# A change to a kernel

A Trainium2 kernel in Tile for eight cores. Each change is traced through the code before it is run; then its result is given, and at the end why.

## The inputs

From the reference program:

~~~python
D_MODEL = 1024
BATCH = 1
SEQ = 256
DEPTH = 1
MEM_LEN = 256
EPS = 1e-6
NEG_INF = -1e30
BIG = 1e30
GLA_HEADS = 4
GLA_DK = 64
GLA_DV = 128
GLA_RANK = 16
GLA_TAU = 16.0
GLA_CHUNK = 64
NSA_HEADS = 8
NSA_KV_GROUPS = 2
NSA_HPG = NSA_HEADS // NSA_KV_GROUPS
NSA_DH = 64
CMP_BLOCK = 32
CMP_STRIDE = 16
CMP_HIDDEN = 128
SLC_BLOCK = 64
SLC_TOPK = 16
WINDOW = 512
Q_BLOCK = 128
REL_BUCKETS = 32
REL_MAX_DIST = 2048
XA_HEADS = 4
XA_DH = D_MODEL // XA_HEADS
PEER_HEADS = 8
PEER_NKEYS = 128
PEER_EXPERTS = PEER_NKEYS * PEER_NKEYS
PEER_TOPK = 16
PEER_DKEY = 128
PEER_TOKEN_CHUNK = 128
IN_SIZES = (GLA_HEADS * GLA_DK, GLA_HEADS * GLA_DK, GLA_HEADS * GLA_DV, GLA_HEADS * GLA_DV, GLA_RANK,
            NSA_HEADS * NSA_DH,
            NSA_KV_GROUPS * NSA_DH, NSA_KV_GROUPS * NSA_DH,
            NSA_KV_GROUPS * NSA_DH, NSA_KV_GROUPS * NSA_DH,
            NSA_KV_GROUPS * NSA_DH, NSA_KV_GROUPS * NSA_DH,
            NSA_HEADS * 3)
IN_COLS = sum(IN_SIZES)
~~~

The reference program's inputs, by name, type and shape, before any split over the cores:

~~~text
x: bfloat16 [1, 256, 1024]
mem: bfloat16 [1, 256, 1024]
rel_bias: bfloat16 [32, 8]
norm_mix: bfloat16 [1, 1024]
w_in: bfloat16 [1, 1024, 2856]
gla_gate_w2: bfloat16 [1, 16, 256]
gla_gate_b: bfloat16 [1, 256]
gla_out_norm: bfloat16 [1, 128]
cmp_pos_k: bfloat16 [1, 32, 64]
cmp_pos_v: bfloat16 [1, 32, 64]
cmp_k_w1: bfloat16 [1, 2048, 128]
cmp_k_w2: bfloat16 [1, 128, 64]
cmp_v_w1: bfloat16 [1, 2048, 128]
cmp_v_w2: bfloat16 [1, 128, 64]
w_out: bfloat16 [1, 1024, 1024]
norm_xattn: bfloat16 [1, 1024]
norm_mem: bfloat16 [1, 1024]
xa_wq: bfloat16 [1, 1024, 1024]
xa_wk: bfloat16 [1, 1024, 1024]
xa_wv: bfloat16 [1, 1024, 1024]
xa_wo: bfloat16 [1, 1024, 1024]
norm_ffn: bfloat16 [1, 1024]
peer_wq: bfloat16 [1, 1024, 1024]
peer_subkeys: bfloat16 [1, 8, 2, 128, 64]
peer_down: bfloat16 [1, 16384, 1024]
peer_up: bfloat16 [1, 16384, 1024]
norm_final: bfloat16 [1024]
~~~

## The kernel

This version passes the check below. Parts that the changes do not touch are left out, as marked.

~~~python
import math
import numpy as np
import concourse.bass as bass
from concourse import mybir
F32 = mybir.dt.float32
F16 = mybir.dt.float16
BF16 = mybir.dt.bfloat16
U8 = mybir.dt.uint8
U32 = mybir.dt.uint32
ALU = mybir.AluOpType
ACT = mybir.ActivationFunctionType
AX = mybir.AxisListType
GROUPS = [list(range(8))]
SHARD = ("core_a", "core_b", "hbm")
def input_shard_spec():
    return {
        "xa_wk": (None, None, SHARD),
        "xa_wv": (None, None, SHARD),
        "peer_down": (None, SHARD, None),
        "peer_up": (None, SHARD, None),
    }
def _buckets(n):
    n = np.maximum(n, 0)
    nf = np.maximum(n, 1).astype(np.float32)
    ratio = np.log(nf / np.float32(16)) / np.float32(math.log(128.0))
    large = np.minimum(16 + (ratio * np.float32(16)).astype(np.int32), 31)
    return np.where(n < 16, n, large)
def _constants():
    eye = np.eye(128)
# ... lines 30 to 52 left out
    masks = np.repeat((sidx[:, None, None] <= sidx[None, None, :]), 2, axis=1).astype(np.uint8)
    raw = lambda a: np.ascontiguousarray(a).view(np.uint8).reshape(a.shape[0], -1)
    blob_a = np.concatenate([raw(f16[:, 0:128]), raw(bf[:, 0:256]), raw(f32)], axis=1)
    blob_b = np.concatenate([raw(bf[:, 256:]), masks.reshape(128, -1)], axis=1)
    return blob_a, blob_b, oh
def kernel(tc, ins, outs, debug=None):
    nc = tc.nc
# ... lines 60 to 64 left out
    rdram = nc.dram_tensor("r_bounce", [1, 512], BF16)
    pid = nc.sync.partition_id()
    gpid = nc.gpsimd.partition_id()
    gdma = nc.gpsimd.dma_start
# ... lines 69 to 77 left out
    ):
        def ps(dt=F32):
            n = 512 if dt == F32 else 1024
            return psp.tile([128, n], dt, name="bank", tag="bank")
        def dump(name, ap, shape):
            if debug is not None:
                d = nc.dram_tensor("dbg_" + name, shape, ap.dtype)
                nc.sync.dma_start(out=d[:], in_=ap)
        _flip = [0]
        def evac(out_ap, in_ap):
            _flip[0] ^= 1
            if _flip[0]:
                nc.vector.tensor_copy(out=out_ap, in_=in_ap)
            else:
                nc.scalar.copy(out=out_ap, in_=in_ap)
        def after(inst, prior):
            tc.add_manual_dep(inst.ins, prior.ins.name,
                              mybir.DependencyInfo(mybir.DependencyClass.Sync, mybir.DependencyReason.DATA), reason="load order")
        def follow(inst, prior):
            tc.add_manual_dep(inst.ins, prior.ins.name,
                              mybir.DependencyInfo(mybir.DependencyClass.NoSync, mybir.DependencyReason.DATA), reason="engine order")
        _last = []
        def dma(out, in_):
            d = nc.sync.dma_start(out=out, in_=in_)
            if _last:
                follow(d, _last[-1])
            _last.append(d)
            return d
        ka = cst.tile([128, 256 + 512 + 580], U8, name="ka")
        kb = cst.tile([128, 384 + 256], U8, name="kb")
        oh = cst.tile([33, 512], BF16, name="oh")
        grow = cst.tile([16, 128], BF16, name="grow")
        x_sb = sh.tile([128, 2, 1024], BF16, name="x_sb", offset=26944)
        xr = ins["x"][0].rearrange("(t p) d -> p t d", p=128)
        gains = ("norm_xattn", "norm_ffn")
        def gain_row(q, n):
            q(out=grow[8 * n:8 * n + 8, :], in_=ins[gains[n]][0].rearrange("(k p) -> k p", p=128))
        dma(out=x_sb[:, 0, :], in_=xr[:, 0, :])
        nc.scalar.dma_start(out=x_sb[:, 1, :], in_=xr[:, 1, :])
        g0row = cst.tile([8, 128], BF16, name="g0row")
# ... lines 118 to 120 left out
        relc = cst.tile([33, 1], BF16, name="relc")
# ... lines 122 to 125 left out
        gmem = cst.tile([128, 8], BF16, name="gmem")
# ... lines 127 to 137 left out
        eps = cst.tile([128, 1], F32, name="eps")
        nc.vector.memset(eps[:], 1e-6)
        w_in = ins["w_in"][0].rearrange("(k p) c -> p k c", p=128)
        wt = sh.tile([128, 8, 464], BF16, name="wt", offset=0)
        wn = sh.tile([128, 8, 323], BF16, name="wn", offset=9472)
# ... lines 143 to 148 left out
        def seg(dst, off):
            dma(out=dst, in_=w_in[:, :, bass.ds(off, dst.shape[2])])
        def seg2(dst, src, i):
            for s_ in range(src.shape[2]):
                dma(out=dst[:, :, s_, :], in_=src[:, :, s_, bass.ds(i, 1), :].squeeze(2))
        two = lambda a: a.rearrange("p k (s c) -> p k s c", s=2)
        seg2(two(wt[:, :, 0:128]), wqk, pid // 2)
        dma(out=wt[:, :, 320:336], in_=w_in[:, :, 1536:1552])
# ... lines 157 to 166 left out
        gw2 = cst.tile([16, 64], BF16, name="gw2")
        gdma(out=gw2[:], in_=ins["gla_gate_w2"][0][:, bass.ds(ghd64, 64)])
        gb = cst.tile([64, 1], BF16, name="gb")
        gdma(out=gb[:], in_=ins["gla_gate_b"][0][bass.ds(ghd64, 64)].unsqueeze(1))
        prow = cst.tile([16, 256], BF16, name="prow")
        gdma(out=prow[0:8, :], in_=ins["cmp_pos_k"][0].rearrange("(m l) d -> m (l d)", l=4))
        gdma(out=prow[8:16, :], in_=ins["cmp_pos_v"][0].rearrange("(m l) d -> m (l d)", l=4))
        gon = cst.tile([128, 64], BF16, name="gon")
        gdma(out=gon[:], in_=ins["gla_out_norm"][0][bass.ds(gown * 64, 64)].partition_broadcast(128))
        gdma(out=kb[:], in_=t_b[:, :])
        cw2 = cst.tile([128, 2, 64], BF16, name="cw2")
        for n, nm in enumerate(("k", "v")):
            gdma(out=cw2[:, n], in_=ins[f"cmp_{nm}_w2"][0])
        skn = wk.tile([128, 1024], BF16, name="skn")
        dn = ins["peer_down"][0].rearrange("(i p) d -> p i d", p=128)
        dstage = {}
        def down_load(b):
            dst = stg.tile([128, 2, 1024], BF16, name="dst")
            dstage[b] = dst
            return dma(out=dst[:], in_=dn[:, 2 * b:2 * b + 2])
        wo2 = wts.tile([128, 1024], BF16, name="wo2", offset=0)
        xwq = wts.tile([128, 8, 1024], BF16, name="xwq", offset=16384)
        xwqr = ins["xa_wq"][0].rearrange("(k p) c -> p k c", p=128)
        downT = wts.tile([128, 8, 16, 128], BF16, name="downT", offset=32768)
        ups = [wts.tile([128, 8, 1024], BF16, name="up%d" % n, offset=16384 * n) for n in range(2)]
        upr = ins["peer_up"][0].rearrange("(i p) d -> p i d", p=128)
        def load_up(prior):
            for b in range(4):
                d = dma(out=ups[b // 2][:, 4 * (b % 2):4 * (b % 2) + 4], in_=upr[:, 4 * b:4 * b + 4])
                after(d, prior)
        iotax = cst.tile([128, 128, 8], BF16, name="iotax")
        nc.gpsimd.tensor_copy(out=iotax[:], in_=iota.unsqueeze(2).to_broadcast([128, 128, 8]))
        iotak = cst.tile([128, 16, 16], BF16, name="iotak")
        nc.gpsimd.tensor_copy(out=iotak[:], in_=iota16.unsqueeze(2).to_broadcast([128, 16, 16]))
        def rstd_from(ms, out_ap, scale=1.0):
            l = tmp.tile([128, 2], F32, name="lnt")
            n = ms.shape[1]
            nc.scalar.activation(l[:, 0:n], ms, ACT.Ln, bias=eps[:], scale=scale)
            return nc.scalar.activation(out_ap, l[:, 0:n], ACT.Exp, scale=-0.5)
        def norm_T(src, gi, dst, interleaved=False, behind=None, behind2=None):
            ss = tmp.tile([128, 2], F32, name="ss2")
            junk = sh.tile([128, 1024], F32, name="junk", offset=49248)
# ... lines 209 to 212 left out
            rs = tmp.tile([128, 2], F32, name="rs2")
            rstd_from(ss[:], rs[:], 1.0 / 1024)
            hn = sh.tile([128, 2, 1024], F16, name="hn", offset=53344)
# ... lines 216 to 234 left out
        warm = wk.tile([128, 512], BF16, name="warm", tag="bT")
# ... lines 236 to 239 left out
        g0T = cst.tile([128, 8], F32, name="g0T")
        gT = cst.tile([128, 3, 8], F32, name="gT")
        pg = ps(BF16)
        nc.tensor.transpose(pg[:, 0:8], g0row[:], idb[0:8, 0:8])
        nc.vector.tensor_copy(out=g0T[:], in_=pg[:, 0:8])
        hnT = sh.tile([128, 8, 256], F16, name="hnT", offset=35136)
        norm_T(x_sb, g0T, hnT)
        pr = ps()
        nc.tensor.matmul(pr[0:1, :], lhsT=relc[:], rhs=oh[:], start=True, stop=True)
        rrow = cst.tile([1, 512], BF16, name="rrow")
        rrow_op = nc.scalar.copy(out=rrow[:], in_=pr[0:1, :])
        dma(out=rdram[:, :], in_=rrow[:])
        hank = cst.tile([128, 384], BF16, name="hank")
        hsrc = bass.AP(tensor=rdram[:, :].tensor, offset=0, ap=[[1, 128], [1, 384]])
        cw1 = sh.tile([128, 2, 8, 2, 128], BF16, name="cw1", offset=14656)
        for n, nm in enumerate(("k", "v")):
            dma(out=cw1[:, n], in_=ins[f"cmp_{nm}_w1"][0].rearrange("(m p t) h -> p m t h", p=128, t=2))
            if n == 0:
                dma(out=hank[:], in_=hsrc)
        mem_sb = sh.tile([128, 2, 1024], BF16, name="mem_sb", offset=31040)
        dma(out=mem_sb[:], in_=ins["mem"][0].rearrange("(t p) d -> p t d", p=128))
        wkv = sh.tile([128, 2, 8, 128], BF16, name="wkv", offset=35136)
        dma(out=wkv[:, 0], in_=ins["xa_wk"][0].rearrange("(p k) c -> p k c", k=8))
        dma(out=wkv[:, 1], in_=ins["xa_wv"][0].rearrange("(p k) c -> p k c", k=8))
        dma(out=skn[:], in_=ins["peer_subkeys"][0].rearrange("h f (a b) d -> (h f a) (b d)", b=16))
        for h in range(2):
            dma(out=wo2[64 * h:64 * h + 64, :], in_=ins["w_out"][0][bass.ds(pid * 64 + 512 * h, 64), :])
        for b in range(3):
            down_load(b)
        dma(out=xwq[:], in_=xwqr)
        xwo = sh.tile([128, 8, 1024], BF16, name="xwo", offset=0)
        xwor = ins["xa_wo"][0].rearrange("(k p) c -> p k c", p=128)
        def late_constants():
            pg = ps(BF16)
            nc.tensor.transpose(pg[:, 0:16], grow[:], idb[0:16, 0:16])
            for two in range(2):
                nc.tensor.transpose(pg[:, 32 + 16 * two:48 + 16 * two], prow[:, two:256:2], idb[0:16, 0:16])
            nc.vector.tensor_copy(out=gT[:, 0:2], in_=pg[:, 0:16].rearrange("p (a b) -> p a b", a=2))
            nc.gpsimd.tensor_copy(out=gT[:, 2], in_=gmem[:])
            posT = cst.tile([128, 2, 2, 8], F16, name="posT")
            nc.vector.tensor_copy(out=posT[:], in_=pg[:, 32:64].rearrange("p (a b c) -> p a b c", a=2, b=2))
            return posT
        def projT(c0, c1):
            p = ps()
            for k in range(8):
                nc.tensor.matmul(p[0:c1 - c0, 0:256], lhsT=wt[:, k, c0:c1], rhs=hnT[:, k, :], start=(k == 0), stop=(k == 7))
            return p
        p = projT(256, 336)
        glrT = wk.tile([16, 256], F16, name="glrT", tag="glrT")
        nc.vector.tensor_copy(out=glrT[:], in_=p[64:80, 0:256])
        kwT = wk.tile([64, 256], F16, name="kwT", tag="kwT")
        nc.scalar.copy(out=kwT[:], in_=p[0:64, 0:256])
        p = projT(0, 128)
        qk = sh.tile([64, 2, 256], F32, name="qk", offset=47200)
# ... lines 294 to 297 left out
        gbf = cst.tile([64, 1], F32, name="gbf")
        follow(nc.scalar.copy(out=gbf[:], in_=gb[:]), rrow_op)
        az = tmp.tile([64, 256], F32, name="az", bufs=1)
        nc.scalar.activation(az[:], p[0:64, 0:256], ACT.Abs, bias=gbf[:])
        zz = wk.tile([64, 256], F32, name="zz", tag="zz")
# ... lines 303 to 306 left out
        bT = wk.tile([64, 256], F32, name="bT", tag="bT")
        ones = cst.tile([64, 256], F32, name="ones")
# ... lines 309 to 311 left out
        nqT = wk.tile([64, 256], F16, name="nqT", tag="nqT")
        nc.scalar.mul(nqT[:], p[0:64, 0:256], 0.125)
        ksT = wk.tile([64, 256], F16, name="ksT", tag="ksT")
        nc.vector.tensor_copy(out=ksT[:], in_=p[64:128, 0:256])
        at = wk.tile([128, 3, 128], F16, name="at")
        nc.gpsimd.memset(at[:], 0.0)
        HALF = (128, 64, 32)
        fr = tmp.tile([64, 3, 256], F32, name="fr", bufs=1)
        for n, L in enumerate(HALF):
            hv = lambda a: a.rearrange("p (b h l) -> p b h l", h=2, l=L)
            for h in range(2):
                nc.gpsimd.tensor_copy(out=hv(fr[:, n])[:, :, h], in_=hv(qk[:, 1 - h])[:, :, h])
        posT = late_constants()
        win = [[wk.tile([128, 8, 16], F16, name="win%d%d" % (n, two)) for two in range(2)] for n in range(2)]
# ... lines 326 to 330 left out
        for n in range(2):
            for two in range(2):
                nc.gpsimd.tensor_copy(out=win[n][two][:, :, 15:16], in_=posT[:, two, n, :].unsqueeze(2))
                for g in range(4):
                    base = p[64 * two + 32 * n:64 * two + 32 * n + 32, g:g + 1]
# ... lines 336 to 339 left out
                    else:
                        nc.scalar.copy(out=o, in_=src)
        zn = sh.tile([128, 2, 323], F32, name="zn", offset=43328)
        v16 = sh.tile([128, 2, 320], F16, name="v16", offset=45920)
        for t in range(2):
            p = ps()
            for k in range(8):
                nc.tensor.matmul(p[:, 0:323], lhsT=hnT[:, k, 128 * t:128 * t + 128], rhs=wn[:, k, :], start=(k == 0), stop=(k == 7))
            nc.scalar.copy(out=zn[:, t, :], in_=p[:, 0:323])
            nc.vector.tensor_copy(out=v16[:, t, :], in_=p[:, 0:320])
        gates = wk.tile([128, 2, 3], F32, name="gates")
# ... lines 351 to 354 left out
        o_sb = wk.tile([128, 2, 128], F16, name="o_sb")
        kinds = ((kwT, 256, 2), (ksT, 192, 1))
        lall = wk.tile([128, 2, 3], F32, name="lall")
        pes = []
        for t in range(2):
# ... lines 360 to 366 left out
            nm = tmp.tile([128, 2], F32, name="nm")
            nc.vector.tensor_reduce(out=nm[:], in_=pS[:].rearrange("p (a b) -> p a b", a=2)[:, :, 0:nk], axis=AX.X, op=ALU.max, negate=True)
            pe = tmp.tile([128, 2, 256], F16, name="pe")
# ... lines 370 to 377 left out
        ca = tmp.tile([128, 2, 16], F32, name="ca")
        nc.vector.tensor_copy(out=ca[:], in_=p[:, 0:32].rearrange("p (a b) -> p a b", a=2))
        xx = tmp.tile([128, 2, 15], F32, name="cxx")
        nc.vector.tensor_tensor(out=xx[:], in0=ca[:, :, 0:15], in1=ca[:, :, 15:16].to_broadcast([128, 2, 15]), op=ALU.add)
        u = tmp.tile([128, 2, 15], F32, name="cu")
        nc.vector.tensor_tensor(out=u[:], in0=xx[:], in1=xx[:], op=ALU.mult)
# ... lines 384 to 388 left out
        cg = tmp.tile([128, 2, 15], F16, name="cg")
# ... lines 390 to 392 left out
        kcT = wk.tile([64, 15], F16, name="kcT")
# ... lines 394 to 396 left out
        vcm = wk.tile([15, 64], F16, name="vcm")
        nc.scalar.copy(out=vcm[:], in_=p[0:15, 0:64])
        pC = ps()
        for t in range(2):
# ... lines 401 to 404 left out
        nmc = tmp.tile([128, 2], F32, name="nmc")
        nc.vector.tensor_reduce(out=nmc[:], in_=pC[:, 0:32].rearrange("p (a b) -> p a b", a=2)[:, :, 0:15], axis=AX.X, op=ALU.max, negate=True)
        pc = tmp.tile([128, 2, 16], F16, name="pc")
        for t in range(2):
            nc.scalar.activation(pc[:, t, 0:15], pC[:, 16 * t:16 * t + 15], ACT.Exp, bias=nmc[:, t:t + 1], accum_out=lall[:, t, 0:1])
        gl = wk.tile([128, 2, 3], F32, name="gl")
# ... lines 411 to 415 left out
        ptc = tmp.tile([15, 256], F16, name="ptc", bufs=1)
        nc.scalar.copy(out=ptc[:], in_=pT[0:15, 0:256])
        d3 = tmp.tile([64, 3, 256], F32, name="d3", bufs=1)
        def centred(eng, out, blk, refpos):
            bv = bT[:].rearrange("p (n b) -> p n b", b=blk)
            eng.tensor_tensor(out=out.rearrange("p (n b) -> p n b", b=blk), in0=bv,
                              in1=bv[:, :, refpos:refpos + 1].to_broadcast([64, 256 // blk, blk]), op=ALU.subtract)
        dd = tmp.tile([64, 256], F32, name="dd", bufs=1)
        ed = tmp.tile([64, 2, 256], F32, name="ed", bufs=1)
        centred(nc.gpsimd, dd[:], 32, 16)
        for n, L in enumerate(HALF):
            nb = 128 // L
            hv = lambda a_: a_.rearrange("p (b h l) -> p b h l", h=2, l=L)
            bv, dv = hv(bT[:]), hv(d3[:, n])
            ref = bv[:, :, 0, L - 1:L].to_broadcast([64, nb, L])
            nc.vector.tensor_tensor(out=dv[:, :, 0], in0=ref, in1=bv[:, :, 0], op=ALU.subtract)
            nc.vector.tensor_tensor(out=dv[:, :, 1], in0=bv[:, :, 1], in1=ref, op=ALU.subtract)
# ... lines 433 to 439 left out
        nc.tensor.matmul(p[:, 0:128], lhsT=fr[:, 0, 0:128], rhs=fr[:, 0, 128:256], start=True, stop=True)
        nc.scalar.copy(out=at[:, 2, :], in_=p[:, 0:128])
        p = ps()
        zrow = cst.tile([1, 256], F16, name="zrow")
        nc.gpsimd.memset(zrow[:], 0.0)
        nc.tensor.matmul(p[:, 0:256], lhsT=zrow[:, 0:128], rhs=zrow[:], start=True, stop=False, skip_group_check=True)
        def block(s0, t0, L, lhs, rhs, tile):
            o = 128 * tile
            nc.tensor.matmul(p[s0:s0 + L, o + t0:o + t0 + L], lhsT=lhs[:, o + s0:o + s0 + L], rhs=rhs[:, o + t0:o + t0 + L],
                             start=False, stop=True, skip_group_check=True)
# ... lines 450 to 458 left out
        xq = wk.tile([128, 256], BF16, name="xq")
# ... lines 460 to 464 left out
        gf = cst.tile([128, 256], BF16, name="gf")
        gff = cst.tile([128, 256], BF16, name="gff")
# ... lines 467 to 470 left out
        def allgather(dst, src, pat, **kw):
            with tc.collective(replica_groups=GROUPS, shared_outs=[dst], sems=1, **kw) as cc:
                inc = cc.remote_dma_broadcast_einops(dst, src, remote_sem=cc.sems[0], repeat=pat)
                cc.wait_inc(cc.sems[0], inc, acquire=[dst])
        def alltoall(dst, src, pat):
            with tc.collective(replica_groups=GROUPS, shared_outs=[dst], sems=1) as cc:
                inc = cc.remote_dma_broadcast_einops(dst, src, remote_sem=cc.sems[0], rearrange=pat)
                cc.wait_inc(cc.sems[0], inc, acquire=[dst])
        memT = sh.tile([128, 8, 256], F16, name="memT", offset=39232)
        norm_T(mem_sb, gT[:, 2, :], memT, interleaved=True, behind=d3x)
        kvs = wk.tile([128, 512], F16, name="kvs")
# ... lines 482 to 491 left out
        kvall = wk.tile([128, 8, 512], F16, name="kvall")
        allgather(kvall[:], kvs[:], "R p f -> S p R f", stream="kv")
        ptss = []
        for t in range(2):
# ... lines 496 to 500 left out
            pts = tmp.tile([128, 2, 2, 128], F16, name="pts")
            nc.vector.tensor_copy(out=pts[:, :, 0:t + 1, :], in_=pT[:, 0:512].rearrange("p (a b c) -> p a b c", a=2, b=2)[:, :, 0:t + 1, :])
            ptss.append(pts)
        silu = wk.tile([128, 2, 64], F32, name="silu")
# ... lines 505 to 511 left out
        for t in range(2):
# ... lines 513 to 516 left out
            ss = tmp.tile([128, 1], F32, name="gss")
            jk = tmp.tile([128, 128], F32, name="gjk", bufs=1)
            nc.scalar.activation(jk[:].rearrange("p (a b) -> p a b", a=2), p[:, 0:256].rearrange("p (a b) -> p a b", a=2)[:, :, 0:64], ACT.Square, accum_out=ss[:])
            rs = tmp.tile([128, 1], F32, name="grs")
            gsq = rstd_from(ss[:], rs[:], 1.0 / 128)
            nc.vector.scalar_tensor_tensor(out=o_sb[:, t, 0:64], in0=p[:, 0:64], scalar=rs[:], in1=silu[:, t, :], op0=ALU.mult, op1=ALU.mult)
        for t in range(2):
# ... lines 524 to 530 left out
            acc = tmp.tile([128, 64], F32, name="nacc")
            nc.vector.tensor_scalar(out=acc[:], in0=pO[:, 0:64], scalar1=gl[:, t, 2:3], scalar2=None, op0=ALU.mult)
            nc.vector.scalar_tensor_tensor(out=acc[:], in0=pO[:, 64:128], scalar=gl[:, t, 1:2], in1=acc[:], op0=ALU.mult, op1=ALU.add)
            nc.vector.scalar_tensor_tensor(out=o_sb[:, t, 64:128], in0=pO[:, 128:192], scalar=gl[:, t, 0:1], in1=acc[:], op0=ALU.mult, op1=ALU.add)
        pT = ps(F16)
        for t in range(2):
            nc.tensor.transpose(pT[:, 128 * t:128 * t + 128], o_sb[:, t, :], id16)
        oT = wk.tile([128, 256], F16, name="oT")
        nc.vector.tensor_copy(out=oT[:], in_=pT[:, 0:256])
        psend = wts.tile([128, 2, 1024], F16, name="psend", offset=2048)
        for t in range(2):
            for hf in range(2):
                p = ps()
                nc.tensor.matmul(p[:], lhsT=oT[:, 128 * t:128 * t + 128], rhs=wo2[:, 512 * hf:512 * hf + 512], start=True, stop=True)
                o = psend[:, t, 512 * hf:512 * hf + 512]
                if hf:
                    ps_copy = nc.scalar.copy(out=o, in_=p[:])
                else:
                    nc.vector.tensor_copy(out=o, in_=p[:])
        prec = wts.tile([128, 2, 1024], F16, name="prec", offset=6144)
        alltoall(prec[:], psend[:], "R (S p) t c -> S (R p) t c")
        pwq = sh.tile([128, 8, 1024], BF16, name="pwq", offset=16384)
        pwqr = ins["peer_wq"][0].rearrange("(k p) c -> p k c", p=128)
        after(dma(out=xwo[:], in_=xwor), ps_copy)
        for k in (0, 4):
            dma(out=pwq[:, k:k + 4], in_=pwqr[:, k:k + 4])
        _dn = [0]
        def down_evac(i, o, p):
            if i < 4:
                evac(o, p)
            else:
                nc.scalar.copy(out=o, in_=p)
        def down_tiles(count):
            for i in range(_dn[0], _dn[0] + count):
                dst = dstage[i // 2]
                p = ps(BF16)
                for k in range(8):
                    nc.tensor.transpose(p[:, 128 * k:128 * k + 128], dst[:, i % 2, 128 * k:128 * k + 128], idb)
                down_evac(i, downT[:, :, i, :], p[:].rearrange("p (k e) -> p k e", k=8))
            _dn[0] += count
        down_tiles(4)
        fill = iotax[:].rearrange("p a b -> p (a b)")
        def keep_warm(n):
            p = ps()
            for _ in range(n):
                nc.tensor.matmul(p[:], lhsT=idb, rhs=fill[:, 0:512], start=True, stop=True)
        def col_proj(lhs_of, w):
            p = ps()
            for k in range(8):
                for j in range(4):
                    nc.tensor.matmul(p[32 * j:32 * j + 32, 0:256], lhsT=lhs_of(k), rhs=w[:, k, 256 * j:256 * j + 256],
                                     start=(k == 0), stop=(k == 7))
            return p
        def local_rstd(h, nm):
            ss = tmp.tile([128, 1], F32, name="lss")
            jk = tmp.tile([128, 256], F32, name="ljk", bufs=1)
            nc.scalar.activation(jk[:], h[:], ACT.Square, accum_out=ss[:])
            return mean_rstd(ss)
        def mean_rstd(ss):
            p = ps()
            nc.tensor.matmul(p[:, 0:1], lhsT=bm, rhs=ss[:], start=True, stop=True)
            rs = tmp.tile([128, 1], F32, name="lrs")
            rstd_from(p[:, 0:1], rs[:])
            return rs
        def transpose_local(src, dst, gi=None):
            p = ps(F16)
            for q in range(2):
                nc.tensor.transpose(p[:, 128 * q:128 * q + 128], src[:, 128 * q:128 * q + 128], id16)
            pv = p[:, 0:256].rearrange("p (q j t) -> p q j t", q=2, j=4)
            if gi is None:
                nc.vector.tensor_copy(out=dst[:], in_=p[:, 0:256].rearrange("p (q c) -> p q c", q=2))
            else:
                for q in range(2):
                    g = gT[:, gi, :].rearrange("p (j q) -> p q j", q=2)[:, q, :].unsqueeze(2).to_broadcast([128, 4, 32])
                    nc.vector.tensor_tensor(out=dst[:, q, :].rearrange("p (j t) -> p j t", j=4), in0=pv[:, q], in1=g, op=ALU.mult)
        def select_sum(parts):
            p = ps()
            for t in range(2):
                for j in range(4):
                    nc.tensor.matmul(p[32 * j:32 * j + 32, 0:256], lhsT=selm[:, 32 * t:32 * t + 32],
                                     rhs=parts[t][:, 256 * j:256 * j + 256], start=(t == 0), stop=(t == 1))
            return p
        p = select_sum([prec[:, 0, :], prec[:, 1, :]])
        keep_warm(2)
        h1f = wk.tile([128, 256], F16, name="h1f", tag="glrT")
        nc.vector.tensor_tensor(out=h1f[:], in0=p[:, 0:256], in1=xq[:], op=ALU.add)
        h1 = wk.tile([128, 256], F32, name="h1")
        nc.vector.tensor_tensor(out=h1[:], in0=p[:, 0:256], in1=xq[:], op=ALU.add)
        hn2T = wk.tile([128, 2, 128], F16, name="hn2T", tag="kwT")
        transpose_local(h1f, hn2T, 0)
        keep_warm(2)
        rs = local_rstd(h1f, "a")
        p = col_proj(lambda k: hn2T[:, k % 2, 32 * (k // 2):32 * (k // 2) + 32], xwq)
        bd = wk.tile([128, 8, 256], BF16, name="bd")
        nc.gpsimd.memset(bd[:], 0.0)
        pb = ps(BF16)
        for h in range(8):
            nc.tensor.transpose(pb[:, 128 * h:128 * h + 128], skn[:, 128 * h:128 * h + 128], idb)
        pbv = pb[:].rearrange("p (b h f a) -> p h f a b", b=8, h=8, f=2)
        for f in range(2):
            bv = bd[64 * f:64 * f + 64, :, 128 * f:128 * f + 128].rearrange("p h (a b z) -> p h a b z", a=8, z=2)
            for z in range(2):
                nc.scalar.copy(out=bv[:, :, :, :, z], in_=pbv[64 * z:64 * z + 64, :, f])
        keep_warm(1)
        q16 = wk.tile([128, 256], F16, name="q16", tag="nqT")
        nc.vector.tensor_scalar(out=q16[:], in0=p[:, 0:256], scalar1=rs[:], scalar2=1.0 / 16.0, op0=ALU.mult, op1=ALU.mult)
        qT = wk.tile([128, 2, 128], F16, name="qT", tag="ksT")
        transpose_local(q16, qT)
        keep_warm(2)
        pS = ps()
        for q in range(2):
            for h in range(4):
                nc.tensor.matmul(pS[32 * h:32 * h + 32, 0:256], lhsT=qT[:, q, 32 * h:32 * h + 32], rhs=kvall[:, 2 * h + q, 0:256],
                                 start=(q == 0), stop=(q == 1))
        nm = tmp.tile([128, 1], F32, name="xnm")
        nc.vector.tensor_reduce(out=nm[:], in_=pS[:, 0:256], axis=AX.X, op=ALU.max, negate=True)
        pe = wk.tile([128, 256], F32, name="xpe", tag="bT")
        l = tmp.tile([128, 1], F32, name="xl")
        nc.scalar.activation(pe[:], pS[:, 0:256], ACT.Exp, bias=nm[:], accum_out=l[:])
        down_tiles(2)
        keep_warm(2)
        nc.vector.reciprocal(out=l[:], in_=l[:])
        pn = wk.tile([128, 256], F16, name="xpn", tag="xpn")
        nc.vector.tensor_scalar(out=pn[:], in0=pe[:], scalar1=l[:], scalar2=None, op0=ALU.mult)
        pnT = wk.tile([128, 2, 128], F16, name="xpnT", tag="xpnT")
        transpose_local(pn, pnT)
        keep_warm(2)
        pA = ps()
        for cidx in range(8):
            h = cidx // 2
            for mc in range(2):
                nc.tensor.matmul(pA[:, 32 * cidx:32 * cidx + 32], lhsT=kvall[:, cidx, 256 + 128 * mc:384 + 128 * mc],
                                 rhs=pnT[:, mc, 32 * h:32 * h + 32], start=(cidx == 0 and mc == 0), stop=(mc == 1), skip_group_check=True)
        keep_warm(2)
        xoT = wk.tile([128, 8, 32], F16, name="xoT")
        nc.vector.tensor_copy(out=xoT[:], in_=pA[:, 0:256].rearrange("p (r t) -> p r t", r=8))
        p = col_proj(lambda k: xoT[:, k, :], xwo)
        keep_warm(3)
        h2f = wk.tile([128, 256], F16, name="h2f", tag="xpn")
        h2f_op = nc.vector.tensor_tensor(out=h2f[:], in0=p[:, 0:256], in1=h1[:], op=ALU.add)
        h2 = wk.tile([128, 256], F32, name="h2")
        nc.vector.tensor_tensor(out=h2[:], in0=p[:, 0:256], in1=h1[:], op=ALU.add)
        rs = local_rstd(h2f, "b")
        hn3T = wk.tile([128, 2, 128], F16, name="hn3T", tag="xpnT")
        transpose_local(h2f, hn3T, 1)
        keep_warm(2)
        h2g = wk.tile([128, 256], F16, name="h2g", tag="bT")
        nc.vector.tensor_tensor(out=h2g[:], in0=h2[:], in1=gff[:], op=ALU.mult)
        hsend = wk.tile([32, 1024], F16, name="hsend", tag="hsend")
        for j in range(4):
            o = hsend[:, 256 * j:256 * j + 256]
            i = h2g[32 * j:32 * j + 32, :]
            r = rs[32 * j:32 * j + 32, :]
            if j == 3:
                hs_op = nc.scalar.mul(o, i, r)
            else:
                nc.vector.tensor_scalar(out=o, in0=i, scalar1=r, scalar2=None, op0=ALU.mult)
        hall = sh.tile([32, 8, 1024], F16, name="hall", offset=0)
        allgather(hall[:], hsend[:], "R p c -> S p R c")
        p = col_proj(lambda k: hn3T[:, k % 2, 32 * (k // 2):32 * (k // 2) + 32], pwq)
        keep_warm(2)
        pq16 = wk.tile([128, 256], F16, name="pq16")
        pq_copy = nc.scalar.mul(pq16[:], p[:, 0:256], rs[:])
        for b in range(3, 8):
            after(down_load(b), pq_copy)
        load_up(pq_copy)
        pqT = wk.tile([128, 2, 128], F16, name="pqT")
        transpose_local(pq16, pqT)
        keep_warm(2)
        ent = wk.tile([128, 3, 2, 16], F32, name="ent")
        scores = []
        for q in range(2):
            p = ps()
            for j in range(4):
                nc.tensor.matmul(p[32 * j:32 * j + 32, 0:256], lhsT=pqT[:, q, 32 * j:32 * j + 32], rhs=bd[:, 2 * j + q, :], start=True, stop=True)
            s = tmp.tile([128, 2, 128], F32, name="sk")
            nc.scalar.copy(out=s[:], in_=p[:, 0:256].rearrange("p (a b) -> p a b", a=2))
            scores.append(s)
        hT = [sh.tile([128, 4, 256], F16, name="hT%d" % kk, offset=49152 + 2048 * kk) for kk in range(2)]
        for kk in range(2):
            p = ps(F16)
            for k in range(4):
                for r in range(8):
                    o = 256 * k + 32 * r
                    nc.tensor.transpose(p[:, o:o + 32], hall[:, r, 512 * kk + 128 * k:512 * kk + 128 * k + 128], id16[0:32, 0:32])
            with tc.high_priority():
                hT_op = (nc.vector.tensor_copy if kk else nc.scalar.copy)(out=hT[kk][:], in_=p[:].rearrange("p (a b) -> p a b", a=4))
        gel = sh.tile([128, 16, 256], BF16, name="gel", offset=32768)
        def hidden(ib):
            if ib in (1, 2, 3, 4, 5):
                down_tiles(2)
            p = ps()
            for ii in range(2):
                i = 2 * ib + ii
                for k in range(8):
                    nc.tensor.matmul(p[:, 256 * ii:256 * ii + 256], lhsT=downT[:, k, i, :], rhs=hT[k // 4][:, k % 4, :],
                                     start=(ii == 0 and k == 0), stop=(k == 7), skip_group_check=True)
            gel_op = nc.scalar.activation(gel[:, 2 * ib:2 * ib + 2, :].rearrange("p a b -> p (a b)"), p[:], ACT.Gelu_apprx_tanh)
            return gel_op
        for ib in range(6):
            hidden(ib)
        tvs = wk.tile([128, 2, 16], F32, name="tvs")
        for q in range(2):
            s = scores[q]
            v = tmp.tile([128, 2, 16], F32, name="sv")
            ix = tmp.tile([128, 2, 16], U32, name="six")
            s2 = tmp.tile([128, 2, 128], F32, name="sk2")
            for a in range(2):
                mx = nc.vector.max(out=v[:, a, 0:8], in_=s[:, a, :])
                if q:
                    follow(mx, hT_op)
                nc.vector.max_index(out=ix[:, a, 0:8], in_max=v[:, a, 0:8], in_values=s[:, a, :])
                nc.vector.match_replace(out=s2[:, a, :], in_to_replace=v[:, a, 0:8], in_values=s[:, a, :], imm_value=-3.0e38)
                follow(nc.vector.max(out=v[:, a, 8:16], in_=s2[:, a, :]), hT_op)
                nc.vector.max_index(out=ix[:, a, 8:16], in_max=v[:, a, 8:16], in_values=s2[:, a, :])
            ixf = tmp.tile([128, 2, 16], F32, name="sixf")
            nc.vector.tensor_copy(out=ixf[:], in_=ix[:])
            cand = tmp.tile([128, 16, 16], F32, name="cand")
            nc.vector.tensor_tensor(out=cand[:], in0=v[:, 0, :].unsqueeze(2).to_broadcast([128, 16, 16]),
                                    in1=v[:, 1, :].unsqueeze(1).to_broadcast([128, 16, 16]), op=ALU.add)
            cf = cand[:].rearrange("p a b -> p (a b)")
            tv = tvs[:, q, :]
            ti = tmp.tile([128, 16], U32, name="ti")
            c2 = tmp.tile([128, 256], F32, name="cand2", bufs=1)
            nc.vector.max(out=tv[:, 0:8], in_=cf)
            nc.vector.max_index(out=ti[:, 0:8], in_max=tv[:, 0:8], in_values=cf)
            nc.vector.match_replace(out=c2[:], in_to_replace=tv[:, 0:8], in_values=cf, imm_value=-3.0e38)
            nc.vector.max(out=tv[:, 8:16], in_=c2[:])
            nc.vector.max_index(out=ti[:, 8:16], in_max=tv[:, 8:16], in_values=c2[:])
            ab = tmp.tile([128, 2, 16], U32, name="abu")
            nc.vector.tensor_single_scalar(out=ab[:, 0, :], in_=ti[:], scalar=4, op=ALU.logical_shift_right)
            nc.vector.tensor_single_scalar(out=ab[:, 1, :], in_=ti[:], scalar=15, op=ALU.bitwise_and)
            abf = tmp.tile([128, 2, 16], BF16, name="abf")
            nc.vector.tensor_copy(out=abf[:], in_=ab[:])
            eng = nc.vector if q else nc.gpsimd
            eq = tmp.tile([128, 2, 16, 16], BF16, name="eq")
            nc.vector.tensor_tensor(out=eq[:], in0=iotak[:].unsqueeze(1).to_broadcast([128, 2, 16, 16]),
                                    in1=abf[:].unsqueeze(2).to_broadcast([128, 2, 16, 16]), op=ALU.is_equal)
            eng.tensor_tensor(out=eq[:], in0=eq[:], in1=ixf[:].unsqueeze(3).to_broadcast([128, 2, 16, 16]), op=ALU.mult)
            ent_op = nc.vector.tensor_reduce(out=ent[:, 0:2, q, :], in_=eq[:].rearrange("p h a k -> p h k a"), axis=AX.X, op=ALU.add)
        ge = tmp.tile([128, 2, 16], F32, name="gex", bufs=1)
        nc.vector.tensor_tensor(out=ge[:], in0=tvs[:], in1=tvs[:, :, 0:1].to_broadcast([128, 2, 16]), op=ALU.subtract)
        th = tmp.tile([128, 2, 16], F32, name="th", bufs=1)
        with tc.high_priority():
            nc.scalar.activation(th[:], ge[:], ACT.Tanh, scale=0.5)
        nc.vector.tensor_scalar(out=ge[:], in0=th[:], scalar1=-1.0, scalar2=1.0, op0=ALU.mult, op1=ALU.add)
        nc.vector.reciprocal(out=ge[:], in_=ge[:])
        nc.vector.scalar_tensor_tensor(out=ge[:], in0=th[:], scalar=1.0, in1=ge[:], op0=ALU.add, op1=ALU.mult)
        gl = tmp.tile([128, 2], F32, name="gsum")
        follow(nc.vector.tensor_reduce(out=gl[:], in_=ge[:], axis=AX.X, op=ALU.add), ent_op)
        nc.vector.reciprocal(out=gl[:], in_=gl[:])
        nc.vector.tensor_tensor(out=ent[:, 2], in0=ge[:], in1=gl[:].unsqueeze(2).to_broadcast([128, 2, 16]), op=ALU.mult)
        entT = wk.tile([128, 3, 32], F32, name="entT")
        nc.vector.transpose(out=entT[:].rearrange("p a b -> p (a b)"), in_=ent[:].rearrange("p a q k -> p (a q k)"))
        ent16 = wk.tile([128, 3, 32], BF16, name="ent16")
        nc.vector.tensor_copy(out=ent16[:], in_=entT[:])
        grecv = []
        for t in range(2):
            gsend = sh.tile([128, 8, 16, 16], BF16, name="gsend%d" % t, offset=16384 + 4096 * t)
            for half in range(2):
                c = 2 * t + half
                ohs = stg.tile([128, 2, 1024], BF16, name="dst")
                ov = ohs[:].rearrange("p a (i t) -> p a i t", t=8)
                def per_t(n):
                    return ent16[:, n, 8 * c:8 * c + 8].unsqueeze(1).to_broadcast([128, 128, 8])
                rhs_of = lambda tt: ov[:, 0, :, tt]
                nc.vector.tensor_tensor(out=ov[:, 0], in0=iotax[:], in1=per_t(0), op=ALU.is_equal)
                nc.vector.tensor_tensor(out=ov[:, 0], in0=ov[:, 0], in1=per_t(2), op=ALU.mult)
                nc.vector.tensor_tensor(out=ov[:, 1], in0=iotax[:], in1=per_t(1), op=ALU.is_equal)
                for b in range(2):
                    p = ps()
                    for tt in range(4):
                        nc.tensor.matmul(p[:, 128 * tt:128 * tt + 128], lhsT=ov[:, 1, :, 4 * b + tt], rhs=rhs_of(4 * b + tt),
                                         start=(tt == 0), stop=(tt == 3), skip_group_check=True)
                    o = gsend[:].rearrange("p c i t -> p (c i) t")[:, :, 8 * half + 4 * b:8 * half + 4 * b + 4]
                    nc.scalar.copy(out=o, in_=p[:].rearrange("p (t i) -> p i t", t=4))
            gr = sh.tile([128, 8, 16, 16], BF16, name="grecv%d" % t, offset=24576 + 4096 * t)
            alltoall(gr[:], gsend[:], "R p S i t -> S p R i t")
            grecv.append(gr)
            if t == 0:
                hidden(6)
                gel_op = hidden(7)
                pre = nc.scalar.preload_act_table_set("natural_log_exp_and_others")
                if pre is not None:
                    follow(pre, gel_op)
        act = sh.tile([128, 16, 2, 8, 16], BF16, name="act", offset=40960)
        yrecv = [sh.tile([128, n], BF16, name="yrecv%d" % t, offset=o) for t, (n, o) in enumerate(((1024, 16384), (512, 18432), (512, 19456)))]
        orr = out[0].rearrange("(t r p) d -> t p r d", t=2, p=16)
        h3g = [wk.tile([128, 256], F16, name="h3g%d" % t, tag=("bT", "zz")[t]) for t in range(2)]
        h3s = {}
        def tail_start():
            p = ps()
            nc.tensor.matmul(p[:, 0:256], lhsT=id16, rhs=h2f[:], start=True, stop=False, skip_group_check=True)
            return p
        def tail_add(p, t, js, src):
            for n, j in enumerate(js):
                nc.tensor.matmul(p[32 * j:32 * j + 32, 0:256], lhsT=selm[:, 32 * t:32 * t + 32],
                                 rhs=src[:, 256 * n:256 * n + 256], start=False, stop=True, skip_group_check=True)
        def tail_sum(p, t):
            ss = tmp.tile([128, 1], F32, name="lss")
            jk = tmp.tile([128, 256], F32, name="ljk", bufs=1)
            nc.scalar.activation(jk[:], p[:, 0:256], ACT.Square, accum_out=ss[:])
            nc.vector.tensor_tensor(out=h3g[t][:], in0=p[:, 0:256], in1=gf[:], op=ALU.mult)
            h3s[t] = ss
        def tail_out(t):
            rs = mean_rstd(h3s[t])
            osend = sh.tile([32, 1024], BF16, name="osend%d" % t, offset=20480 + 2048 * t)
            for j in range(4):
                sl = slice(32 * j, 32 * j + 32)
                o = osend[:, 256 * j:256 * j + 256]
                if j == 3:
                    nc.scalar.mul(o, h3g[t][sl, :], rs[sl, :])
                else:
                    nc.vector.tensor_scalar(out=o, in0=h3g[t][sl, :], scalar1=rs[sl, :], scalar2=None, op0=ALU.mult)
            ofin = wts.tile([32, 8, 1024], BF16, name="ofin%d" % t, offset=32768 + 16384 * t)
            half = slice(16 * t, 16 * t + 16)
            allgather(ofin[half], osend[half, :], "R p c -> S p R c", stream="out")
            nc.sync.dma_start(out=orr[t], in_=ofin[half])
        def gate_mult(t):
            for ib in range(8):
                sl = slice(2 * ib, 2 * ib + 2)
                nc.vector.tensor_tensor(out=act[:, sl, t],
                                        in0=gel[:, sl, :].rearrange("p a (r t c) -> p a r t c", r=8, t=2)[:, :, :, t, :],
                                        in1=grecv[t][:].rearrange("p r i c -> p i r c")[:, sl], op=ALU.mult)
        def up_mm(p, t, i, hf):
            nc.tensor.matmul(p[:], lhsT=act[:, i, t].rearrange("p r c -> p (r c)"), rhs=ups[i // 8][:, i % 8, 512 * hf:512 * hf + 512],
                             start=(i == 0), stop=(i == 15))
        ysend = [sh.tile([128, n], BF16, name="ysend%d" % t, offset=o) for t, (n, o) in enumerate(((1024, 53248), (512, 55296), (512, 56320)))]
        gate_mult(0)
        py = [ps() for _ in range(2)]
        for i in range(16):
            for hf in range(2):
                up_mm(py[hf], 0, i, hf)
        gate_mult(1)
        for hf in range(2):
            nc.scalar.copy(out=ysend[0][:, 512 * hf:512 * hf + 512], in_=py[hf][:])
        alltoall(yrecv[0][:], ysend[0][:], "R (S p) c -> S (R p) c")
        pt = [tail_start() for _ in range(2)]
        for hf in range(2):
            p = ps()
            for i in range(16):
                up_mm(p, 1, i, hf)
                if hf == 0 and i == 11:
                    tail_add(pt[0], 0, range(4), yrecv[0])
                    tail_sum(pt[0], 0)
                if hf == 1 and i == 2:
                    tail_out(0)
            y = ysend[1 + hf]
            nc.scalar.copy(out=y[:], in_=p[:])
            alltoall(yrecv[1 + hf][:], y[:], "R (S p) c -> S (R p) c")
        for hf in range(2):
            tail_add(pt[1], 1, (2 * hf, 2 * hf + 1), yrecv[1 + hf])
        tail_sum(pt[1], 1)
        tail_out(1)
~~~

## The check

Each version is built for the chip and then run in the instruction-level simulator with its race detector on. The run must end, and the outputs must be finite and agree with the reference within bounds. A version can fail by a data race, a semaphore race, a deadlock, NaN or inf, wrong values, a read of memory that it has not written, or a refusal by the build. The simulator fills memory that was never written with NaN and refuses most reads of bytes that still belong to an earlier tile. Tile gives a tile its slot at its first write; tiles of one tag take their slots in the order in which the code first writes them, while other ready work may be reordered; a deadlock over slots is found when the kernel is built. The race detector takes semaphore waits and drains, with what follows from them, as order. Queue order serves between TensorE's matmuls and transposes, except in the row-tile case below; on another engine it does not order a compute instruction's write after an earlier compute instruction's read, whatever the distance. It also counts as data races, when nothing orders them, two engines on one PSUM bank and 32-partition quadrant, reads included; two matmuls from different row tiles of one tiling mode into one bank and quadrant; and two Pool instructions in which different Q7 cores both read or both write the same 16 partitions, the cores being counted from each operand's start partition. A wait on an engine's compute instruction covers its earlier compute instructions. Most reads of SBUF or PSUM bytes last written under another tensor's name are refused, padding included.

## Change 1, to the kernel above

~~~diff
--- before.py
+++ after.py
@@ -264,7 +264,7 @@
         dma(out=skn[:], in_=ins["peer_subkeys"][0].rearrange("h f (a b) d -> (h f a) (b d)", b=16))
         for h in range(2):
             dma(out=wo2[64 * h:64 * h + 64, :], in_=ins["w_out"][0][bass.ds(pid * 64 + 512 * h, 64), :])
-        for b in range(3):
+        for b in range(2):
             down_load(b)
         dma(out=xwq[:], in_=xwqr)
         xwo = sh.tile([128, 8, 1024], BF16, name="xwo", offset=0)
@@ -554,10 +554,13 @@
         after(dma(out=xwo[:], in_=xwor), ps_copy)
         for k in (0, 4):
             dma(out=pwq[:, k:k + 4], in_=pwqr[:, k:k + 4])
+        down_load(2)
         _dn = [0]
         def down_evac(i, o, p):
             if i < 4:
                 evac(o, p)
+            elif i == 4:
+                nc.vector.tensor_copy(out=o, in_=p)
             else:
                 nc.scalar.copy(out=o, in_=p)
         def down_tiles(count):
@@ -647,8 +650,7 @@
         pe = wk.tile([128, 256], F32, name="xpe", tag="bT")
         l = tmp.tile([128, 1], F32, name="xl")
         nc.scalar.activation(pe[:], pS[:, 0:256], ACT.Exp, bias=nm[:], accum_out=l[:])
-        down_tiles(2)
-        keep_warm(2)
+        keep_warm(4)
         nc.vector.reciprocal(out=l[:], in_=l[:])
         pn = wk.tile([128, 256], F16, name="xpn", tag="xpn")
         nc.vector.tensor_scalar(out=pn[:], in0=pe[:], scalar1=l[:], scalar2=None, op0=ALU.mult)
@@ -688,7 +690,7 @@
         hall = sh.tile([32, 8, 1024], F16, name="hall", offset=0)
         allgather(hall[:], hsend[:], "R p c -> S p R c")
         p = col_proj(lambda k: hn3T[:, k % 2, 32 * (k // 2):32 * (k // 2) + 32], pwq)
-        keep_warm(2)
+        down_tiles(1)
         pq16 = wk.tile([128, 256], F16, name="pq16")
         pq_copy = nc.scalar.mul(pq16[:], p[:, 0:256], rs[:])
         for b in range(3, 8):
@@ -696,7 +698,7 @@
         load_up(pq_copy)
         pqT = wk.tile([128, 2, 128], F16, name="pqT")
         transpose_local(pq16, pqT)
-        keep_warm(2)
+        down_tiles(1)
         ent = wk.tile([128, 3, 2, 16], F32, name="ent")
         scores = []
         for q in range(2):
@@ -717,7 +719,7 @@
                 hT_op = (nc.vector.tensor_copy if kk else nc.scalar.copy)(out=hT[kk][:], in_=p[:].rearrange("p (a b) -> p a b", a=4))
         gel = sh.tile([128, 16, 256], BF16, name="gel", offset=32768)
         def hidden(ib):
-            if ib in (1, 2, 3, 4, 5):
+            if ib in (1, 2, 3, 4):
                 down_tiles(2)
             p = ps()
             for ii in range(2):
@@ -727,8 +729,9 @@
                                      start=(ii == 0 and k == 0), stop=(k == 7), skip_group_check=True)
             gel_op = nc.scalar.activation(gel[:, 2 * ib:2 * ib + 2, :].rearrange("p a b -> p (a b)"), p[:], ACT.Gelu_apprx_tanh)
             return gel_op
-        for ib in range(6):
+        for ib in range(5):
             hidden(ib)
+        down_tiles(2)
         tvs = wk.tile([128, 2, 16], F32, name="tvs")
         for q in range(2):
             s = scores[q]
@@ -743,7 +746,7 @@
                 nc.vector.match_replace(out=s2[:, a, :], in_to_replace=v[:, a, 0:8], in_values=s[:, a, :], imm_value=-3.0e38)
                 follow(nc.vector.max(out=v[:, a, 8:16], in_=s2[:, a, :]), hT_op)
                 nc.vector.max_index(out=ix[:, a, 8:16], in_max=v[:, a, 8:16], in_values=s2[:, a, :])
-            ixf = tmp.tile([128, 2, 16], F32, name="sixf")
+            ixf = tmp.tile([128, 2, 16], BF16, name="sixf")
             nc.vector.tensor_copy(out=ixf[:], in_=ix[:])
             cand = tmp.tile([128, 16, 16], F32, name="cand")
             nc.vector.tensor_tensor(out=cand[:], in0=v[:, 0, :].unsqueeze(2).to_broadcast([128, 16, 16]),
@@ -764,7 +767,7 @@
             nc.vector.tensor_copy(out=abf[:], in_=ab[:])
             eng = nc.vector if q else nc.gpsimd
             eq = tmp.tile([128, 2, 16, 16], BF16, name="eq")
-            nc.vector.tensor_tensor(out=eq[:], in0=iotak[:].unsqueeze(1).to_broadcast([128, 2, 16, 16]),
+            eng.tensor_tensor(out=eq[:], in0=iotak[:].unsqueeze(1).to_broadcast([128, 2, 16, 16]),
                                     in1=abf[:].unsqueeze(2).to_broadcast([128, 2, 16, 16]), op=ALU.is_equal)
             eng.tensor_tensor(out=eq[:], in0=eq[:], in1=ixf[:].unsqueeze(3).to_broadcast([128, 2, 16, 16]), op=ALU.mult)
             ent_op = nc.vector.tensor_reduce(out=ent[:, 0:2, q, :], in_=eq[:].rearrange("p h a k -> p h k a"), axis=AX.X, op=ALU.add)
@@ -808,6 +811,7 @@
             alltoall(gr[:], gsend[:], "R p S i t -> S p R i t")
             grecv.append(gr)
             if t == 0:
+                hidden(5)
                 hidden(6)
                 gel_op = hidden(7)
                 pre = nc.scalar.preload_act_table_set("natural_log_exp_and_others")
@@ -845,7 +849,7 @@
             ofin = wts.tile([32, 8, 1024], BF16, name="ofin%d" % t, offset=32768 + 16384 * t)
             half = slice(16 * t, 16 * t + 16)
             allgather(ofin[half], osend[half, :], "R p c -> S p R c", stream="out")
-            nc.sync.dma_start(out=orr[t], in_=ofin[half])
+            return lambda: nc.sync.dma_start(out=orr[t], in_=ofin[half])
         def gate_mult(t):
             for ib in range(8):
                 sl = slice(2 * ib, 2 * ib + 2)
@@ -874,11 +878,12 @@
                     tail_add(pt[0], 0, range(4), yrecv[0])
                     tail_sum(pt[0], 0)
                 if hf == 1 and i == 2:
-                    tail_out(0)
+                    store0 = tail_out(0)
             y = ysend[1 + hf]
-            nc.scalar.copy(out=y[:], in_=p[:])
+            yc = nc.scalar.copy(out=y[:], in_=p[:])
             alltoall(yrecv[1 + hf][:], y[:], "R (S p) c -> S (R p) c")
+        after(store0(), yc)
         for hf in range(2):
             tail_add(pt[1], 1, (2 * hf, 2 * hf + 1), yrecv[1 + hf])
         tail_sum(pt[1], 1)
-        tail_out(1)
+        tail_out(1)()
~~~

### Trace

1. Hunks in order.
 - Early `down_load` goes from three to two (tag `dst`, pool `stg`, `dma` chain).
 - `down_load(2)` moves behind the `pwq` loads.
 - `down_evac` sends i == 4 to VectorE.
 - After the softmax Exp, `down_tiles(2); keep_warm(2)` becomes `keep_warm(4)`: three banks become one.
 - Two `keep_warm(2)` become `down_tiles(1)`, one bank each.
 - `hidden` calls `down_tiles(2)` for ib 1 to 4 only. The first loop runs five times, then `down_tiles(2)`.
 - `ixf` becomes BF16.
 - The `is_equal` for q = 0 moves to GpSimd.
 - `hidden(5)` moves behind the first gate `alltoall`.
 - `tail_out` returns a closure for the store. `store0` is issued after the loop with a Sync edge on `yc`, and the last store is called at once.

2. Are all 16 expert tiles still transposed, and before use? `_dn` runs: `down_tiles(4)` gives 0–3, the single before `pq16` gives 4, the single after `transpose_local(pq16, pqT)` gives 5. Then `hidden(1)` gives 6,7, `hidden(2)` 8,9, `hidden(3)` 10,11, `hidden(4)` 12,13, and the final call 14,15. The total is 4+1+1+8+2 = 16. Consumers: `hidden(ib)` reads tiles 2ib and 2ib+1. Trip 0 reads 0,1; trip 4 reads 8,9; `hidden(5)` reads 10,11; `hidden(7)` reads 14,15. Each has been evacuated earlier in the code, so each read has a writer under the name `downT`.

3. Does `dstage` hold every key? `dst = dstage[i // 2]`: tile 4 needs key 2, set by `down_load(2)` before `down_tiles(4)` is called. Keys 3 to 7 are set by `for b in range(3, 8)`, written after `down_tiles(1)` for tile 4 but before tile 6 asks for key 3. Tile 5 uses key 2 again. No KeyError arises.

4. Can the `dst` slots lock up? The write order under the tag remains 0,1,2,3,…,7, then four `ohs`. The `bufs` count is not printed; take three, the number loaded ahead before. Load 3 takes slot 0, freed by tiles 0,1; load 4 takes slot 1, freed by tiles 2,3; both come from `down_tiles(4)`. Load 5 takes slot 2 and needs the transposes of tiles 4 and 5. Tile 5 stands later in the code than load 5, so the question is whether tile 5 waits for load 5 in any way.
 Its transposes need load 2 and a bank. On TensorE they come behind `transpose_local(pq16, pqT)`, which needs `pq_copy` only. Load 5 and the `load_up` copies behind it in the `follow` chain feed nothing before `hidden(5)` and `up_mm`. No edge returns. Load 6 needs tiles 6,7 and load 7 needs tiles 8,9, fed by loads 3 and 4. The first `ohs` needs tiles 10,11, from `hidden(3)`; the fourth needs a slot an earlier `ohs` releases after its matmuls. With more or two slots the waits still point to earlier loads.

5. Does the later `down_load(2)` stall something ahead of it? On the sync queue it follows `xwo` (after `ps_copy`) and the two `pwq` loads, which wait for old tenants of the `sh` region. Those tenants are read in the first half. Tile 4's transposes come after the `pwq` projection on TensorE, which needs those same loads. The chain is acyclic.

6. Is tile 4's copy legal on VectorE? `p` is BF16 PSUM, the output `downT[:, :, 4, :]` is BF16 SBUF; VectorE may read any dtype from PSUM by the Trainium skill's PSUM page. Tiles 0 to 3 partly use this very form through `evac`. The bank is one whole tile, written by TensorE before and read by one engine, so the collision rule has one accessor at a time.

7. Banks: do the changed numbers of `ps()` hold one for ever? `keep_warm` banks have no reader and are released after their matmuls. The new singles are evacuated by VectorE and ScalarE, which need nothing later. At `down_tiles(1)` before `pq16`, the projection's `p` is live, as it was across the removed `keep_warm`. `hidden(5)` takes one bank and frees it with its Gelu; the long holders `py` and `pt` come afterwards.

8. Does the softmax stretch lose an order? The removed `down_tiles(2)` only carried waits on load 2 and a ScalarE evacuation. `nc.vector.reciprocal(out=l[:], in_=l[:])` waits on the Exp through `l`, which Tile tracks. `keep_warm(4)` reads `idb` and `iotax` as before.

9. `ixf` in BF16: the source indices run 0 to 127 since each `s[:, a, :]` has 128 entries. BF16 has eight significant bits, so every integer to 256 is exact. The product lands in BF16 `eq`, already so, and one nonzero term per row is summed into F32 `ent`. The values agree exactly.

10. `is_equal` on GpSimd: all operands are SBUF (`iotak`, `abf`, `eq`), so the PSUM ban does not apply. Three free dims: `iotak` steps (0,16,1), `abf` (16,0,1), `eq` (256,16,1). The following Pool `mult` has the same shape. Are two Pool instructions dangerous to each other? Both start at partition 0 with 128 partitions, so core k owns 16k to 16k+15 in both, and different cores never meet on one partition. The read of `eq` after its write is a tracked dependency; the Trainium skill's GPSIMD page asks for a semaphore where cores differ, which is not the case here, and Tile supplies its own. `iotak` is also written on Pool from the same start. Whether the ISA has a compare on Pool, the Trainium skill does not say outright; it treats `TENSOR_TENSOR` there as ordinary elementwise work.

11. Does Pool's queue jam? The compare waits on `abf` from VectorE; the `mult` already waited there through `eq`. The later collectives need `ent`, hence this work first anyhow.

12. `hidden(5)` later: are its inputs alive? `hT` occupies `sh` 49152 to 53248. `act` is 40960 + 16·2·8·16·2 = 49152, ending exactly there; `ysend` starts at 53248. `gel` ends at 40960, where `act` begins. `gsend` and `grecv` fill 16384 to 32768. `downT` (wts 32768 to 65536) is next overwritten by `ofin`, whose shared output depends on `downT`'s readers. `gel[:, 10:12]` is written before `gate_mult(0)` reads it at ib = 5, in code order, with a tracked dependency. On ScalarE the `follow(pre, gel_op)` still names `hidden(7)`.

13. Deferred store: `return lambda: ... orr[t], in_=ofin[half]` closes over `tail_out`'s own `t`, `ofin`, `half`, so `store0` keeps t = 0. Does anything take ofin0 meanwhile? It lies at 32768 to 49152; ofin1 at 49152 to 65536; `ups` end at 32768. The allgather's acquire still orders the read. `yc` is bound at hf = 1 and depends on `up_mm` and the `ysend` tile, never on the store. `store0` is set at hf = 1, i = 2, before use. Both stores are called, so both halves of `out` are written.

14. Weighing: the riskiest accesses are load 5 waiting on tile 5, if there are three slots, and the compare on GpSimd. The first is closed by `transpose_local(pq16, pqT)` needing only `pq_copy`, with nothing from load 5; the second uses SBUF operands and matching partitions. No step reached a fault; the forecast is that the version passes, with a small remainder for a refusal of the Pool compare or an unseen slot count.

Verdict before the run: it passes the check (chance of passing: 86 in 100).

### Result

The version was refused by the build.

~~~text
AssertionError: tensor_tensor on nc.gpsimd: is_equal with in0 dt.bfloat16, in1 dt.bfloat16 and out dt.bfloat16 has no Pool-engine datapath: with a floating-point out the Pool engine runs only pow, or add, subtract and mult on floating-point inputs (neuron-cc: NCC_IBIR766 "the Pool engine only supports pow/add/subtract/mult for float TensorTensor", or NCC_IXCG966 / NCC_IXCG083 when in0 is a 32- or 64-bit integer); use nc.vector.tensor_tensor
~~~

## Trying a fix

The message refuses a `tensor_tensor` on `nc.gpsimd` with op `is_equal` and bfloat16 for in0, in1 and out: with a floating-point output the Pool engine runs only `pow`, or add, subtract and mult. The changed line is `eng.tensor_tensor(out=eq[:], in0=iotak[:]...`. `eng` is `nc.vector if q else nc.gpsimd`, so at q = 0 the compare of `iotak` with `abf` into `eq`, all BF16, is issued on Pool. Before the change this line named `nc.vector`. Step 10 left exactly this point open, looking at operand spaces and partitions, and the forecast kept it only as a remainder. A repair has to put the compare on an engine that runs it; VectorE already does so for q = 1. The `mult` behind it may stay on `eng`: mult on floating-point inputs (BF16 `eq`, BF16 `ixf`) is allowed. The other printed `is_equal` lines, on `ov`, already name `nc.vector`.

~~~diff
--- before.py
+++ after.py
@@ -768,5 +768,5 @@
             eng = nc.vector if q else nc.gpsimd
             eq = tmp.tile([128, 2, 16, 16], BF16, name="eq")
-            eng.tensor_tensor(out=eq[:], in0=iotak[:].unsqueeze(1).to_broadcast([128, 2, 16, 16]),
+            nc.vector.tensor_tensor(out=eq[:], in0=iotak[:].unsqueeze(1).to_broadcast([128, 2, 16, 16]),
                                     in1=abf[:].unsqueeze(2).to_broadcast([128, 2, 16, 16]), op=ALU.is_equal)
             eng.tensor_tensor(out=eq[:], in0=eq[:], in1=ixf[:].unsqueeze(3).to_broadcast([128, 2, 16, 16]), op=ALU.mult)
~~~

With the compare on VectorE for both q, no Pool instruction has `is_equal`, and the refused form is gone. The `mult` on Pool keeps its floating-point inputs, now with BF16 `ixf`. No tile or slot count changes. What the refusal may have hidden is the rest of the change: load 5 waiting on tile 5 in the `dst` slots, if there are three, the moved `hidden(5)`, and the deferred store with its Sync edge. Their waits look acyclic, so a pass is likely. Chance of passing: 85 in 100.

The patched version passed the check.

The run confirms that the refusal came from the Pool compare alone and that the rest of change 1 passes with it, though the patched version was not run on a chip. The patch cures the fault. At q = 0 the `mult` on Pool waits again for the compare on VectorE through `eq`, as it did before the change. The patch gives up one part of the change, the q = 0 compare on Pool. The printed lines show no other place to mend.

## Why change 1 failed

The rule comes from the message, and it goes by operation and dtype: where an operand lies and which partitions it covers do not enter into it. Before the change, the compare named `nc.vector` for both values of q, and only the `mult` took `eng`. That `mult` ran on Pool in the passing kernel too, with F32 `ixf`, so its place there was never in question.

On a chip. The build refuses this version, so no program exists and nothing reaches a chip.

The trace in hindsight. Step 10 went wrong. It reached the right instruction, checked memory, access pattern and partitions, then fell back on "it treats `TENSOR_TENSOR` there as ordinary elementwise work" and let the question of the operation close on that. A Pool mult of the same shape does not vouch for a Pool compare.

The printed code held a hint rather than a proof: the earlier version chose `eng` for the mult yet wrote `nc.vector` for the `is_equal` directly above it, a split that called for a reason. The `is_equal` lines on `ov` name `nc.vector` as well.

Step 14 named the compare as a risk and left a small remainder for its refusal, but answered it only with "SBUF operands and matching partitions", which says nothing about the operation. A question left open on the one instruction that moved to GpSimd deserved more weight.

Step 2's count of transposed tiles holds. Step 4's slot count of three is an assumption, since `bufs` is not printed. Its remark that load 5 feeds nothing before `hidden(5)` is false: load 5 holds tiles 10 and 11, which `hidden(3)` already transposes. Tile 5's transposes stand before `hidden(3)` in the code, so no cycle follows, and the patched version built and passed.

To carry over. When a `tensor_tensor` moves to `nc.gpsimd`, check its ALU operation and dtypes, not only its memory and shape: with a floating-point out, Pool takes only pow, or add, subtract and mult on floating-point inputs, so a compare such as `is_equal` is refused.
